# A change to a kernel

A Trainium2 kernel in Tile. Each change is traced through the code before it is run; then its result is given, and at the end why.

## The inputs

From the reference program:

~~~python
D_MODEL = 1024
BATCH = 1
SEQ = 1024
DEPTH = 1
MIX_WIDTH = D_MODEL
HGRN_WIDTH = MIX_WIDTH // 2
CONV_WIDTH = MIX_WIDTH - HGRN_WIDTH
HGRN_HEAD_DIM = 128
HGRN_HEADS = HGRN_WIDTH // HGRN_HEAD_DIM
CONV_GROUPS = 4
CONV_GROUP_DIM = CONV_WIDTH // CONV_GROUPS
CONV_TAPS = 3
CHUNK = 64
IN_COLS = 4 * HGRN_WIDTH + 3 * CONV_WIDTH
PEER_HEADS = 8
PEER_NKEYS = 128
PEER_EXPERTS = PEER_NKEYS * PEER_NKEYS
PEER_QDIM = 256
PEER_HALF = PEER_QDIM // 2
PEER_TOPK = 16
TOKEN_BLOCK = 128
EPS = 1e-6
kernel_name = "hymba_hgrn2_shortconv_peer_adaln"
_drawn_inputs = setup_inputs
def setup_inputs(seed: int = 0) -> dict:
    key = jax.random.key(seed)
    ks = jax.random.split(key, 17)
    f32 = jnp.float32
    D = D_MODEL
    return {
        "x": jax.random.normal(ks[0], (BATCH, SEQ, D), f32),
        "c": jax.random.normal(ks[1], (BATCH, D), f32),
        "w_ada": jax.random.normal(ks[2], (DEPTH, D, 6 * D), f32) * (0.5 * D ** -0.5),
        "b_ada": jax.random.normal(ks[3], (DEPTH, 6 * D), f32) * 0.02,
        "norm1_w": 1.0 + 0.02 * jax.random.normal(ks[4], (DEPTH, D), f32),
        "w_in": jax.random.normal(ks[5], (DEPTH, D, IN_COLS), f32) * D ** -0.5,
        "hgrn_lb_logits": jax.random.normal(ks[6], (DEPTH + 1, HGRN_WIDTH), f32) * 0.5,
        "hgrn_onorm_w": 1.0 + 0.02 * jax.random.normal(ks[7], (DEPTH, HGRN_WIDTH), f32),
        "conv_w": jax.random.normal(ks[8], (DEPTH, CONV_TAPS, CONV_WIDTH), f32) * CONV_TAPS ** -0.5,
        "conv_onorm_w": 1.0 + 0.02 * jax.random.normal(ks[9], (DEPTH, CONV_WIDTH), f32),
        "w_out": jax.random.normal(ks[10], (DEPTH, MIX_WIDTH, D), f32) * MIX_WIDTH ** -0.5,
        "norm2_w": 1.0 + 0.02 * jax.random.normal(ks[11], (DEPTH, D), f32),
        "peer_w_query": jax.random.normal(ks[12], (DEPTH, D, PEER_HEADS * PEER_QDIM), f32) * D ** -0.5,
        "peer_sub_keys": jax.random.normal(ks[13], (DEPTH, PEER_HEADS, 2, PEER_NKEYS, PEER_HALF), f32) * PEER_HALF ** -0.5,
        "peer_u": jax.random.normal(ks[14], (DEPTH, PEER_EXPERTS, D), f32) * D ** -0.5,
        "peer_v": jax.random.normal(ks[15], (DEPTH, PEER_EXPERTS, D), f32),
        "final_norm_w": 1.0 + 0.02 * jax.random.normal(ks[16], (D,), f32),
    }
def setup_inputs(seed=0):
    import zlib
    import numpy as np
    out = dict(_drawn_inputs(seed))
    spreads = {}
    factors = {'norm1_w': 3.2,
     'hgrn_onorm_w': 51.003,
     'conv_onorm_w': 117.301,
     'final_norm_w': 26.598,
     'norm2_w': 22.288}
    for name, (base, spread) in spreads.items():
        noise = np.random.default_rng([zlib.crc32(name.encode()), seed]).standard_normal(out[name].shape)
        drawn = base * np.exp(spread * noise) if base else spread * noise
        out[name] = __import__('jax').numpy.asarray(drawn.astype(out[name].dtype))
    for name, factor in factors.items():
        out[name] = (out[name] * factor).astype(out[name].dtype)
    return out
~~~

## The kernel

This version passes the check below. Parts that the changes do not touch are left out, as marked.

~~~python
from contextlib import ExitStack
import concourse.bass as bass
import concourse.tile as tile
from concourse import mybir
from concourse.bass import IndirectOffsetOnAxis
F32 = mybir.dt.float32
F32R = mybir.dt.float32r
F16 = mybir.dt.float16
BF16 = mybir.dt.bfloat16
I32 = mybir.dt.int32
U32 = mybir.dt.uint32
AF = mybir.ActivationFunctionType
OP = mybir.AluOpType
AX = mybir.AxisListType
PSUM = bass.MemoryType.PSUM
DRAM = bass.MemoryType.DRAM
P = 128
S = 1024
DM = 1024
KC = DM // P
assert DM == 4 ** 5
HS = S // 2
HT = HS // P
NH = 4
EPS = 1e-6
HEADS = 8
TOPK = 16
NK = 128
NEG = -3.0e38
TD = 640
REST = S - TD
SPL = [(0, 320), (320, 320)]
DT = -(-TD // P)
WT = [min(P, TD - t * P) for t in range(DT)]
GG = [(t, min(P, REST - t)) for t in range(0, REST, P)]
NG = len(GG)
FULL = REST // P
assert REST % P == 0 and TD % P == 0
SB = 3
GB = 4
TG = 64 if TD % 64 == 0 else 32
NTG = TD // TG
GSCALE = 2.0 ** 15
EARLY = 40
EARLIES = [b for b in range(NK) if b % 3 == 1][:EARLY]
SLOTS = SB + 2
ROWS = 4
TB = 8
NE = 3.6
NF = 2.1
MID = 1
WL = 3
WS = SLOTS + 2
VS = SLOTS + 2
WB = 2
WJ = 0
PAIRS = [(0, 2), (2, 4)]
VORDER = [(0, 1), (2, 3), (4,)]
FIXED = (1, 3, 4)
RB = 0.15
RD = 0.0
DG = 2
MODS = [(), (2,), (4,), (3,)]
MH = 8
MQ = 4
MB = 4
ROWSEC = [(0, 1), (), (), ()]
WARM = 12
PK = 6
NL = 3
PQ = 2
FILLS = [6, 5, 5, 4]
WI = 5
WH = 3
WA = 1
RE = 0.1
RF = 0.0
RG = 0.5
RATES = {"B": RB, "D": RD, "E": RE, "F": RF, "G": RG}
SPREAD = 0.97
LENS = [TOPK // (a + 1) for a in range(TOPK)]
STARTS = [sum(LENS[:a]) for a in range(TOPK + 1)]
NCAND = STARTS[-1]
def bcast_rows(ap, n=P):
    return bass.AP(tensor=ap.tensor, offset=ap.offset, ap=[[0, n]] + [list(d) for d in ap.ap])
def dup(w):
    return P // w if P % w == 0 else 1
def build(tc, A, out, dbg=None):
    nc = tc.nc
    V, C, G, T, SY = nc.vector, nc.scalar, nc.gpsimd, nc.tensor, nc.sync
    dbg = dbg or {}
    def pool(st, name, bufs=1, side="left", space=None):
        kw = {} if space is None else {"space": space}
        if space is DRAM:
            return st.enter_context(tc.tile_pool(name=name, bufs=bufs, **kw))
        if space is PSUM:
            return st.enter_context(tc.tile_pool(name=name, bufs=bufs, reuse_waits="tile", **kw))
        return st.enter_context(tc.tile_pool(name=name, bufs=bufs, side=side, reuse_waits="tile", **kw))
    def split(hi, lo, src):
        C.activation(hi, src, AF.Copy)
        V.tensor_tensor(lo, src, hi.bitcast(F32), op=OP.subtract)
    def raw_tile(pl, shape, name, lb):
        return pl.tile(shape, F32R, name=name + "l", bufs=lb).bitcast(F32)
    def halves_of(pl, raw, shape, name, lb, hb):
        hi = pl.tile(shape, F32R, name=name + "h", bufs=hb)
        lo = pl.tile(shape, F32R, name=name + "l", bufs=lb)
        split(hi, lo, raw)
        return hi, lo
    def rsqrt(r, v, tmp, e=0):
        V.tensor_scalar(tmp.bitcast(I32), v.bitcast(I32), 1, None, op0=OP.logical_shift_right)
        V.tensor_scalar(r.bitcast(I32), tmp.bitcast(I32), -1.0, float(0x5F3759DF + (e << 23)), op0=OP.mult, op1=OP.add)
        V.tensor_scalar(v, v, -0.5 / 4 ** e, None, op0=OP.mult)
        for _ in range(3):
            if len(v.shape) == 2 and v.shape[1] == 1:
                V.scalar_tensor_tensor(tmp, r, v, r, op0=OP.mult, op1=OP.mult)
            else:
                V.tensor_tensor(tmp, r, r, op=OP.mult)
                V.tensor_tensor(tmp, tmp, v, op=OP.mult)
            V.scalar_tensor_tensor(r, tmp, 1.5, r, op0=OP.add, op1=OP.mult)
    root = ExitStack()
    with root:
        scratch = pool(root, "scratch", space=DRAM)
        x1d = scratch.tile([S, DM], F32, name="x1d")
        h2d = scratch.tile([max(REST, 1), DM], F32, name="h2d")
        gd = scratch.tile([NK // GB, P, NTG, GB, TG], F32, name="gd")
        ged = scratch.tile([max(len(EARLIES), 1), P, TD], F32, name="ged")
        scd = scratch.tile([FULL * P, 16, P], F32, name="scd")
        g2d = scratch.tile([1, DM], F32, name="g2d")
        consts = pool(root, "consts")
        steps = [P // dup(w) for _, w in GG]
        idx = consts.tile([P, sum(steps)], I32, name="idx")
        gkg = consts.tile([P, sum(steps)], F32, name="gkg")
        def small(name, shape, src):
            a = consts.tile(shape, F32, name=name)
            SY.dma_start(a, A[src])
            return a
        stQ = ExitStack()
        h2p = pool(stQ, "h2dense", side="right")
        h2 = {(k, n): h2p.tile([P, TD], F32R, name=f"h2{n}{k}") for k in range(KC) for n in "hl"}
        total = FULL * (16 * 1.0 + 1.5 + 8 * 0.7 + 4.0 + 7.0) + sum(P // dup(w) * 2.34 for _, w in GG) + 2.0
        bg = {"back": None, "spent": 0.0, "due": 0.0}
        def advance(cost):
            if bg["back"] is None:
                return
            bg["due"] += cost
            while bg["spent"] < bg["due"]:
                bg["spent"] += next(bg["back"], 1e9)
        up = pool(stQ, "up", side="right")
        convs = [12 + i for i in range(12)]
        fills = [[3 * h + 3, 3 * h + 4] if h < NH - 1 else [] for h in range(NH)]
        for h, n in enumerate(FILLS):
            fills[h] += [3 * h + 2] if h < NH - 2 else []
            while len(fills[h]) < n:
                fills[h].append(convs.pop(0))
        assert not convs
        fills = [[("win", i) for i in f] for f in fills]
        mixes = [("win", 0), ("win", 1)] + sum(fills, []) + [("win", 3 * NH - 4), ("win", 3 * NH - 1)]
        queries = [("wq", hp) for hp in range(16)]
        order = mixes + (queries if NG else []) + mixes + queries
        order += [("uT", b) for b in EARLIES] + [("uT", b) for b in range(NK) if b not in EARLIES]
        raws, halves = {}, {}
        taken = [0]
        extra, deep = {}, set()
        def fetch(n):
            if n < len(order) and n not in raws:
                src, i = order[n]
                raws[n] = raw_tile(up, [P, KC, P], "w", WL)
                SY.dma_start(raws[n], A[src][i])
        def halve(n):
            if n < len(order) and n not in halves:
                fetch(n)
                if n in extra:
                    halves[n] = halves_of(extra[n], raws[n], [P, KC, P], "wx", 1, 1)
                else:
                    halves[n] = halves_of(up, raws[n], [P, KC, P], "w", WL, 2)
        def deepen(pl, first, n, every):
            for i in range(n):
                if i % every == every - 1:
                    extra[first + i] = pl
                if 0 < i < n - 1:
                    deep.add(first + i)
        def reach(n):
            return 2 if n in deep else 1
        def stationary(src, i):
            n = taken[0]
            assert order[n] == (src, i), (order[n], src, i)
            taken[0] += 1
            for m in range(n, n + reach(n)):
                halve(m)
            fetch(n + reach(n))
            return halves[n]
        def ahead():
            n = taken[0]
            for m in range(n, n + reach(n)):
                halve(m)
            fetch(n + reach(n))
        stF = ExitStack()
        keep = pool(stF, "keep")
        gate1 = keep.tile([P, DM], F32, name="gate1")
        def rows4(pl, name, dt, cols):
            t = pl.tile([P, HT * DM], F32R, name=name, bufs=1)
            t = t if dt == F32R else t.bitcast(dt)
            v = t.rearrange("p (a b) -> p a b", b=cols)
            return [v[:, i] for i in range(HT * DM // cols)]
        vt = keep.tile([P, HT, 512], F32, name="vt")
        carry = keep.tile([P, NH, P], F32, name="carry")
        ucarry = keep.tile([P, 4, 2], F32, name="ucarry")
        V.memset(ucarry, 0.0)
        psB = pool(stF, "psB", space=PSUM)
        def bank(name):
            return psB.tile([P, 512], F32, name=name, bufs={"pp": 4, "ps": 2, "po": 2}[name])
# ... lines 212 to 215 left out
        def load_x(xs, half):
            for t in range(HT):
                r = half * HS + t * P
                SY.dma_start(xs[t], A["x"][r:r + P])
        ct = small("ct", [P, KC], "ct")
        xs = rows4(xsp, "xs", F32, DM)
        cs = consts.tile([P, KC], F32, name="cs")
        C.activation(cs, ct, AF.Sigmoid)
        V.tensor_tensor(cs, cs, ct, op=OP.mult)
        jp = consts.tile([P, P], I32, name="jp")
        G.iota(jp, pattern=[[1, P]], base=0, channel_multiplier=-1)
        ident = consts.tile([P, P], F32, name="ident")
        V.tensor_scalar(ident, jp, 0.0, None, op0=OP.is_equal)
        ones = consts.tile([P, P], F32, name="ones")
        V.memset(ones, 1.0)
        pw = bank("po")
        for _ in range(WARM):
            T.matmul(pw[:, :P], ones, ones, start=True, stop=True)
        modc = consts.tile([P, 6, KC], F32, name="modc")
        a1 = consts.tile([P, KC], F32, name="a1")
        a2 = consts.tile([P, KC], F32, name="a2")
        banks = [bank]
        def mod_cols(sec, acc, j0, n):
            pc = banks[0]("po")
            for j in range(n):
                T.matmul(pc[:, j:j + 1], acc[:, j * P:(j + 1) * P], ones[:, 0:1], start=True, stop=True)
            V.tensor_tensor(modc[:, sec, j0:j0 + n], pc[:, :n], badac[:, sec, j0:j0 + n], op=OP.add)
        def weigh(acc, wa, k, kk):
            if kk == 0:
                V.tensor_scalar(acc, wa[:, k], cs[:, 0:1], None, op0=OP.mult)
            else:
                V.scalar_tensor_tensor(acc, wa[:, k], cs[:, kk:kk + 1], acc, op0=OP.mult, op1=OP.add)
        MW = DM // MQ
        MC = KC // MQ
        def mod_load(sec, d):
            wa = wap.tile([P, KC, MW], F32, name="wah", bufs=MB)
            SY.dma_start(wa, A["wada"][sec, :, :, d * MW:(d + 1) * MW])
            return wa
        def mod_part(sec, wa, d):
            acc = wap.tile([P, MW], F32, name="macch", bufs=2)
            for k in range(KC):
                weigh(acc, wa, k, k)
            mod_cols(sec, acc, d * MC, MC)
        def mod_part_rows(sec, wa, d):
            pr = bank("ps")[:1, :MW]
            for k in range(KC):
                T.matmul(pr, cs[:, k:k + 1], wa[:, k], start=(k == 0), stop=(k == KC - 1))
            row = wap.tile([P, MW], F32, name="mrow", bufs=2)[:1]
            C.activation(row, pr, AF.Copy)
            pc = bank("po")
            for j in range(MC):
                T.matmul(pc[:, j:j + 1], row[:, j * P:(j + 1) * P], ones[:1, :1], start=True, stop=True)
            sl = slice(d * MC, (d + 1) * MC)
            V.tensor_tensor(modc[:, sec, sl], pc[:, :MC], badac[:, sec, sl], op=OP.add)
        def mod_acc(pl, sec):
            acc = pl.tile([P, DM], F32, name="macc", bufs=2)
            for k0 in range(0, KC, 2):
                wa = pl.tile([P, 2, DM], F32, name="wa", bufs=2)
                SY.dma_start(wa, A["wada"][sec, :, k0:k0 + 2])
                for k in range(2):
                    weigh(acc, wa, k, k0 + k)
            return acc
        def mod_row(sec, dst, acc):
            SY.dma_start(dst, bcast_rows(A["badar"][sec]))
            for j in range(2):
                pc = banks[0]("pp")
                sl = slice(j * 512, (j + 1) * 512)
                T.matmul(pc, ones, acc[:, sl], start=True, stop=True)
                V.tensor_tensor(dst[:, sl], pc, dst[:, sl], op=OP.add)
        ss1 = consts.tile([P, 2, HT], F32, name="ss1")
        r1 = consts.tile([P, HT], F32, name="r1")
        tm1 = consts.tile([P, HT], F32, name="tm1")
        def norm1(xs, pl):
            for t in range(HT):
                for j in range(2):
                    sq = pl.tile([P, HS], F32, name="hraw", bufs=2)
                    C.activation(sq, xs[t][:, j * HS:(j + 1) * HS], AF.Square, accum_out=ss1[:, j, t:t + 1])
            V.scalar_tensor_tensor(ss1[:, 0], ss1[:, 0], DM * EPS, ss1[:, 1], op0=OP.add, op1=OP.add)
            rsqrt(r1, ss1[:, 0], tm1, 5)
            for t in range(HT):
                C.activation(xs[t], xs[t], AF.Copy, scale=r1[:, t:t + 1])
        def lnT1(xs, pl, k, h1, onact=False):
            pt = bank("ps")
            for t in range(HT):
                T.transpose(pt[:, t * P:(t + 1) * P], xs[t][:, k * P:(k + 1) * P], ident)
            h = pl.tile([P, HS], F32, name="hraw", bufs=2)
            if k % 2 or onact:
                C.activation(h, pt, AF.Identity, scale=a1[:, k:k + 1], bias=modc[:, 0, k:k + 1])
            else:
                V.tensor_scalar(h, pt, a1[:, k:k + 1], modc[:, 0, k:k + 1], op0=OP.mult, op1=OP.add)
            split(h1[0][k], h1[1][k], h)
        def values(k, pvs, wi, h1):
            for t in range(HT):
                for l, r in ((h1[0][k], wi[0]), (h1[0][k], wi[1]), (h1[1][k], wi[0])):
                    T.matmul(pvs[t], l[:, t * P:(t + 1) * P], r, start=(k == 0 and l is h1[0][k] and r is wi[0]),
                             stop=(k == KC - 1 and l is h1[1][k]))
        def wi_load(pl, k, lb=3, hb=2, ahead=0, wait=[]):
            if k == 0:
                wait.clear()
            for n in range(len(wait) + k, min(k + ahead + 1, KC)):
                wait.append(raw_tile(pl, [P, 512], "wi", lb))
                SY.dma_start(wait[-1], A["wini"][:, n])
            return halves_of(pl, wait.pop(0), [P, 512], "wi", lb, hb)
        badac = small("badac", [P, 6, KC], "badac")
        n1c = small("n1c", [P, KC], "n1c")
        wip = pool(st0, "wip", side="right")
        def mods_part(d, was):
            for sec in range(2):
                (mod_part_rows if sec in ROWSEC[d] else mod_part)(sec, was[sec], d)
            sl = slice(d * MC, (d + 1) * MC)
            V.scalar_tensor_tensor(a1[:, sl], modc[:, 1, sl], 1.0, n1c[:, sl], op0=OP.add, op1=OP.mult)
# ... lines 327 to 346 left out
        onw = consts.tile([P, 8], F32, name="onw")
        SY.dma_start(onw[:, :4], A["onh"])
        SY.dma_start(onw[:, 4:], A["onc"])
        lb = consts.tile([P, NH], F32, name="lb")
        oml = consts.tile([P, NH], F32, name="oml")
        lbe = consts.tile([P, 2, NH], F32, name="lbe")
        lbm = consts.tile([P, NH], F32, name="lbm")
# ... lines 354 to 361 left out
        lbc = consts.tile([P, NH], F32, name="lbc")
        V.tensor_scalar(lbc, lb, 2.0 ** -60, None, op0=OP.max)
        pi = consts.tile([P, 1], I32, name="pi")
        G.iota(pi, pattern=[[1, 1]], base=0, channel_multiplier=1)
        sel = consts.tile([P, 63], F32, name="sel")
        V.memset(sel, 0.0)
        V.memset(sel[:, 31:32], 1.0)
        idr = consts.tile([32, 32], F32R, name="idr")
        V.tensor_copy(idr, ident[:32, :32])
        stT = ExitStack()
        iota16i = pool(stT, "tmp").tile([P, TOPK, HEADS], I32, name="iota16i")
        G.iota(iota16i, pattern=[[1, TOPK], [0, HEADS]], base=0, channel_multiplier=0)
        iota16 = consts.tile([P, TOPK, HEADS], BF16, name="iota16")
        V.tensor_copy(iota16, iota16i)
        stT.close()
        def mixing(half, mods, h1, og):
# ... lines 378 to 398 left out
            stats = hw.tile([32, P], F32, name="stats")
            first = [True]
            def group_sums(g, sq):
                pst = bank("pp")
                for c in range(HT):
                    r = g * HT + c
                    T.matmul(pst[:32, :P], sel[:, 31 - r:63 - r], sq[:, c * P:(c + 1) * P],
                             start=(c == 0), stop=(c == HT - 1))
                if first[0]:
                    V.tensor_copy(stats, pst[:32, :P])
                    first[0] = False
                else:
                    V.tensor_tensor(stats, stats, pst[:32, :P], op=OP.add)
            def group_stats(g, src):
                sq = hw.tile([P, HS], F32, name="sq", bufs=2)
                C.activation(sq, src, AF.Square)
                pend.append(lambda: group_sums(g, sq))
            kks, bs_, qs, qes, sss = {}, {}, {}, {}, {}
            def f_block(h):
                pf = proj(3 * h)
                kk = kks[h] = hg.tile([P, HS], F32, name="kk", bufs=2)
                C.activation(kk, pf, AF.Sigmoid, scale=-1.0)
                C.activation(kk, kk, AF.Copy, scale=oml[:, h:h + 1])
                lf = hg.tile([P, HS], F32, name="qe")
                C.activation(lf, pf, AF.Sigmoid)
                C.activation(lf, lf, AF.Ln, scale=oml[:, h:h + 1], bias=lbc[:, h:h + 1])
                b = bs_[h] = hg.tile([P, HT, P], F32, name="b", bufs=2)
                for c in range(HT):
                    V.tensor_tensor_scan(b[:, c], ones, lf[:, c * P:(c + 1) * P], 0.0, op0=OP.mult, op1=OP.add)
            def q_block(h):
                pq = proj(3 * h + 1)
                qs[h] = hg.tile([P, HS], F32, name="q", bufs=2)
                C.activation(qs[h], pq, AF.Copy)
            def g_block(h, late=False):
                pg = proj(3 * h + 2)
                sg = hw.tile([P, HS], F32, name="sq", bufs=2) if late else og[h]
                C.activation(sg, pg, AF.Sigmoid)
                V.tensor_tensor(sg, sg, pg, op=OP.mult)
                if late:
                    V.tensor_tensor(og[h], og[h], sg, op=OP.mult)
            cc = {}
            def c_block(g):
                pc = proj(12 + 3 * g)
                cc[g] = hw.tile([P, HS], F32, name="cc", bufs=1)
                C.activation(cc[g], pc, AF.Copy)
            def x_block(g):
                px = proj(13 + 3 * g)
                u = hw.tile([P, HS + 2], F32, name="u", bufs=1)
                V.tensor_copy(u[:, :2], ucarry[:, g])
                V.tensor_tensor(u[:, 2:HS + 2], cc[g], px, op=OP.mult)
                V.tensor_copy(ucarry[:, g], u[:, HS:HS + 2])
                y = og[4 + g]
                V.tensor_scalar(y, u[:, 2:HS + 2], cw[:, 2, g:g + 1], None, op0=OP.mult)
                V.scalar_tensor_tensor(y, u[:, 1:HS + 1], cw[:, 1, g:g + 1], y, op0=OP.mult, op1=OP.add)
                V.scalar_tensor_tensor(y, u[:, :HS], cw[:, 0, g:g + 1], y, op0=OP.mult, op1=OP.add)
            def b_block(g):
                pb = proj(14 + 3 * g)
                y = og[4 + g]
                V.tensor_tensor(y, y, pb, op=OP.mult)
                group_stats(4 + g, y)
            f_block(0)
            q_block(0)
            masks = [hg.tile([P, P], I32, name=f"mask{i}") for i in range(8)]
            kd0 = hg.tile([P, HT, P], F32, name="kd")
# ... lines 463 to 471 left out
            sT = hg.tile([P, HT, P], F32, name="sT")
            V.memset(sT, 0.0)
            def hgrn(h):
                kk, b, q = kks[h], bs_[h], qs[h]
                bf = b.rearrange("p c t -> p (c t)")
                def diagonal(X, Y):
                    ps_ = bank("ps").rearrange("p (c t) -> p c t", t=P)
                    for c in range(HT):
                        cs_ = slice(c * P, (c + 1) * P)
                        T.matmul(ps_[:, c], X[:, cs_], Y[:, cs_], start=True, stop=True)
                    V.copy_predicated(sT, masks[7][:, None, :].to_broadcast([P, HT, P]), ps_)
                    advance(0.9 * RATES["B"])
                def level(l, X):
                    L = 1 << l
# ... lines 486 to 499 left out
                def states():
                    n = HT if half == 0 else HT - 1
                    kd = hg.tile([P, HT, P], F32, name="kd")
# ... lines 503 to 505 left out
                    qe = qes[h] = hg.tile([P, HS], F32, name="qe")
                    C.activation(qe, bf, AF.Exp)
                    V.tensor_tensor(qe, qe, q, op=OP.mult)
                    el = hg.tile([P, HT, 1], F32, name="el", bufs=2)
# ... lines 510 to 518 left out
                    Ss = sss[h] = hg.tile([P, HT, P], F32, name="Ss")
# ... lines 520 to 530 left out
                for l in range(6, -1, -1):
                    if l == 3:
                        yield from states()
                    L = 1 << l
                    X = hw.tile([P, HS], F32, name="X", bufs=3)
# ... lines 536 to 560 left out
            def block(n):
                if n < 12:
                    (f_block, q_block, g_block)[n % 3](n // 3)
                else:
                    (c_block, x_block, b_block)[n % 3]((n - 12) // 3)
# ... lines 566 to 579 left out
            rs = hw.tile([32, P], F32, name="rs")
            tms = hw.tile([32, P], F32, name="tms")
            rsqrt(rs, stats, tms)
            rsh = keep.tile([32, P], F32R, name="rsh")
            rsl = keep.tile([32, P], F32R, name="rsl")
# ... lines 585 to 603 left out
        ssd = consts.tile([P, 2, HT], F32, name="ssd")
        rd = consts.tile([P, HT], F32, name="rd")
        tmd = consts.tile([P, HT], F32, name="tmd")
        def w_out(yp, wop, half, og, finish, between=None, after=None):
            yh, yl = (rows4(yp, n, F32R, HS) for n in ("yh", "yl"))
            woh, wol = (rows4(keep, n, F32R, 512) for n in ("h1h", "h1l"))
            def residual(j, t, pm):
                sl = slice(j * 512, (j + 1) * 512)
                xt = wop.tile([P, 512], F32, name="xt" if half else "hT", bufs=2)
                r = half * HS + t * P
                SY.dma_start(xt, A["x"][r:r + P, sl])
                V.tensor_tensor(x1[:, t, sl], pm, gate1[:, sl], op=OP.mult)
                V.tensor_tensor(x1[:, t, sl], x1[:, t, sl], xt, op=OP.add)
                sq = xt if half else wop.tile([P, 512], F32, name="hraw", bufs=2)
                C.activation(sq, x1[:, t, sl], AF.Square, accum_out=ssd[:, j, t:t + 1])
            def products(pm, k, t):
                for l, r in ((yh[k], woh[k]), (yh[k], wol[k]), (yl[k], woh[k])):
                    T.matmul(pm, l[:, t * P:(t + 1) * P], r, start=(k == 0 and l is yh[k] and r is woh[k]),
                             stop=(k == KC - 1 and l is yl[k]))
            def load(j, k):
                raw = wop.tile([P, 512], F32, name="woraw", bufs=2)
                SY.dma_start(raw, A["wout"][k * P:(k + 1) * P, j * 512:(j + 1) * 512])
                split(woh[k], wol[k], raw)
# ... lines 627 to 641 left out
            x1 = keep.tile([P, HT * DM], F32R, name="og", bufs=1).bitcast(F32).rearrange("p (t d) -> p t d", d=DM)
# ... lines 643 to 669 left out
        def norm2(wop, half, x1, hg2):
            o = REST if half == 0 else 0
            c0 = half * HS - REST + o
            for k in range(KC):
# ... lines 674 to 676 left out
                h = wop.tile([P, 512], F32, name="hT", bufs=2)
# ... lines 678 to 697 left out
        def norm2_part(wop, rows, t0, t1):
# ... lines 699 to 701 left out
            for k0 in range(0, KC, m):
                pt = bank("pp").rearrange("p (a b) -> p a b", b=n)
                h = wop.tile([P, 512], F32, name="hT", bufs=2).rearrange("p (a b) -> p a b", b=n)
# ... lines 705 to 715 left out
        def mod_fill(sec, pl):
            acc = mod_acc(pl, sec)
            if sec == 2:
                mod_row(2, gate1, acc)
            else:
                mod_cols(sec, acc, 0, KC)
                if sec == 5:
                    g2 = pl.tile([P, DM], F32, name="g2row")
                    mod_row(5, g2, acc)
                    SY.dma_start(g2d, g2[0:1])
# ... lines 726 to 751 left out
        for _ in n2:
            pass
        stD.close()
        def query(pl, hp, hs, spl, tiles, new_pq, new_sc, sink, n):
            wh, wl = stationary("wq", hp)
            qT = pl.tile([P, n], F32, name="qT", bufs=2)
# ... lines 758 to 769 left out
            def score():
                for j in range(0, len(tiles), 3):
                    sc = new_sc().rearrange("p (c e) -> p c e", e=P)
                    part = list(enumerate(tiles[j:j + 3]))
                    for i, (o, w) in part:
                        T.matmul(sc[:w, i], qT[:, o:o + w], keysT[0][:, hp], start=True, stop=True)
                    for i, (o, w) in part:
                        sink(hp, j + i, w, sc[:w, i])
# ... lines 778 to 781 left out
        qg = pool(stE, "qg", side="right")
        deepen(qg, len(mixes), 16, DG)
        keysT[0] = qg.tile([P, 16, P], F32, name="keysT")
        SY.dma_start(keysT[0], A["keysT"])
        sgs = {}
        def sink_gather(hp, g, w, sc):
            if hp % 2 == 0 and g == 0:
                sgs[0] = qg.tile([P, FULL, 2, P], F32, name="sg", bufs=2)
            s_ = sgs[0]
            C.activation(s_[:w, g, hp % 2], sc, AF.Copy)
            if hp % 2:
                o = GG[g][0]
                C.dma_start(scd[o:o + w, hp - 1:hp + 1], s_[:w, g])
# ... lines 795 to 799 left out
        def top16(pl, vals, n, tsv, tiv):
            w = vals.shape[0]
            s2 = pl.tile([P, P], F32, name="s2", bufs=2)[:w, :n]
            V.max(tsv[:, 0:8], vals)
            V.max_index(tiv[:, 0:8], tsv[:, 0:8], vals)
            V.match_replace(s2, tsv[:, 0:8], vals, NEG)
            V.max(tsv[:, 8:16], s2)
            V.max_index(tiv[:, 8:16], tsv[:, 8:16], s2)
        def candidates(new, top, ts, bs, bp):
            w = ts.shape[0]
            tsv = ts.rearrange("p (h c) a -> p h c a", c=2)
            cand = new("cand", [HEADS, NCAND], F32)
            a = 0
            while a < TOPK:
                n = LENS[a]
                e = a
                while e < TOPK and LENS[e] == n:
                    e += 1
                m = e - a
                V.tensor_tensor(cand[:, :, STARTS[a]:STARTS[e]].rearrange("p h (m n) -> p h m n", n=n),
                                tsv[:, :, 0, a:e, None].to_broadcast([w, HEADS, m, n]),
                                tsv[:, :, 1, None, :n].to_broadcast([w, HEADS, m, n]), op=OP.add)
                a = e
            yield 1.5
            for h in range(HEADS):
                top(cand[:, h], NCAND, bs[:, h], bp[:, h])
                yield 0.7
        def softmax(new, bs, gk_):
            w, n = bs.shape[:2]
            be = new("be", [n, HEADS, TOPK], F32)
            V.tensor_tensor(be, bs, bs[:, :, :, 0:1].to_broadcast([w, n, HEADS, TOPK]), op=OP.subtract)
            C.activation(be, be, AF.Exp)
            sm = new("sm", [n, HEADS, 1], F32)
            V.tensor_reduce(sm, be, axis=AX.X, op=OP.add)
            V.reciprocal(sm, sm)
            V.tensor_tensor(gk_.rearrange("p n k h -> p n h k"), be, sm.to_broadcast([w, n, HEADS, TOPK]), op=OP.mult)
        def digits(new, bp):
            n = bp.shape[1]
            pf = new("pf", [n, TOPK, HEADS], BF16)
            V.tensor_copy(pf, bp.rearrange("p n h k -> p n k h"))
            code = new("code", [n, TOPK, HEADS], BF16)
            tmp = new("ctmp", [n, TOPK, HEADS], BF16)
            V.tensor_copy(code, pf)
            for r in range(2, 9):
                V.tensor_scalar(tmp, pf, float(STARTS[r]), float(TOPK - LENS[r - 1]), op0=OP.is_ge, op1=OP.mult)
                V.tensor_tensor(code, code, tmp, op=OP.add)
            V.tensor_scalar(tmp, pf, float(-STARTS[8]), 0.0, op0=OP.add, op1=OP.max)
            V.tensor_scalar(tmp, tmp, float(TOPK - 1), None, op0=OP.mult)
            V.tensor_tensor(code, code, tmp, op=OP.add)
            ci = new("ci", [n, TOPK, HEADS], I32)
            V.tensor_copy(ci, code)
            ai = new("ai", [n, TOPK, HEADS], I32)
            V.tensor_scalar(ai, ci, 4, None, op0=OP.logical_shift_right)
            V.tensor_scalar(ci, ci, 15, None, op0=OP.bitwise_and)
            V.tensor_copy(pf, ai)
            V.tensor_copy(code, ci)
            return pf, code
        def pick(new, ab, ti, dst):
            w = ti.shape[0]
            tib = new("tib", [2, TOPK, HEADS], BF16)
            V.tensor_copy(tib, ti.rearrange("p (h c) a -> p c a h", c=2))
            sh = [w, TOPK, TOPK, HEADS]
            for c in range(2):
                oh = new("oh", [TOPK, TOPK, HEADS], BF16)
                V.tensor_tensor(oh, ab[c][:, :, None, :].to_broadcast(sh),
                                iota16[:w, None, :, :].to_broadcast(sh), op=OP.is_equal)
                V.tensor_tensor(oh, oh, tib[:, c, None, :, :].to_broadcast(sh), op=OP.mult)
                n = TOPK // 2
                while n > 1:
                    V.tensor_tensor(oh[:, :, :n], oh[:, :, :n], oh[:, :, n:2 * n], op=OP.add)
                    n //= 2
                V.tensor_tensor(dst[c], oh[:, :, 0], oh[:, :, 1], op=OP.add)
                yield 3.5
        def norm_store(pl, o, w, parts, fw, r, sq, queue=None):
            sf = pl.tile([P, 4], F32, name="sf", bufs=3)[:w]
            for j in range(2):
                C.activation(sq[:w], parts[j], AF.Square, accum_out=sf[:, j:j + 1])
            V.scalar_tensor_tensor(sf[:, 0:1], sf[:, 0:1], DM * EPS, sf[:, 1:2], op0=OP.add, op1=OP.add)
            rsqrt(sf[:, 2:3], sf[:, 0:1], sf[:, 3:4], 5)
            for j in range(2):
                sl = slice(j * 512, j * 512 + 512)
                V.scalar_tensor_tensor(r[:w, sl], parts[j], sf[:, 2:3], fw[:w, sl], op0=OP.mult, op1=OP.mult)
            (queue or SY).dma_start(out[o:o + w], r[:w])
        gp = pool(stQ, "gp", side="right")
        WORDS = {F32: 1, I32: 1, U32: 1, BF16: 2}
        def grow(n=P):
            return gp.tile([P, DM], F32, name="grow_", bufs=ROWS)[:n]
        taken_rows = [0]
        def background():
            for g in range(FULL):
                arenas = {a: [gp.tile([P, DM], F32, name=a, bufs=1), 0] for a in ("hx", "gacc", "more")}
                def new(name, shape, dt):
                    k = WORDS[dt]
                    size = 1
                    for d in shape:
                        size *= d
                    words = -(-size // k)
                    if name == "oh":
                        t = grow()
                        pos = 0
                    else:
                        ar = next(a for a in arenas.values() if a[1] + words <= a[0].shape[1])
                        t, pos = ar
                        ar[1] += words
                    t = t[:, pos:pos + words]
                    t = t if dt == F32 else t.bitcast(dt)
                    if len(shape) == 3:
                        return t.rearrange("p (a b c) -> p a b c", b=shape[1], c=shape[2])
                    return t.rearrange("p (a b) -> p a b", b=shape[1])
                ts_ = new("ts", [16, TOPK], F32)
                ti_ = new("ti", [16, TOPK], U32)
                for hp in range(16):
                    if hp % 4 == 0:
# ... lines 913 to 915 left out
                    yield 1.0
                i1_, i2_, gk_ = (new(a, [TOPK, HEADS], F32) for a in ("i1", "i2", "gk"))
                bs_ = new("bs", [1, HEADS, TOPK], F32)
                bp_ = new("bp", [1, HEADS, TOPK], U32)
                yield from candidates(new, lambda v, m, a, b: top16(gp, v, m, a, b), ts_, bs_[:, 0], bp_[:, 0])
                softmax(new, bs_, gk_[:, None])
                ab_ = digits(new, bp_)
                yield 4.0
                yield from pick(new, [a[:, 0] for a in ab_], ti_, [i1_, i2_])
                i1f, i2f, gkf = (a.rearrange("p k h -> p (k h)") for a in (i1_, i2_, gk_))
                sl = slice(sum(steps[:g]), sum(steps[:g + 1]))
                V.scalar_tensor_tensor(idx[:, sl], i1f, float(NK), i2f, op0=OP.mult, op1=OP.add)
                V.tensor_copy(gkg[:, sl], gkf)
            for g, (o, w) in enumerate(GG):
                c_ = dup(w)
                n, st_ = w * c_, P // c_
                GR = min(32, st_)
                s0 = sum(steps[:g])
                hx = gp.tile([P, DM], F32, name="hx", bufs=1)[:n]
                for c in range(c_):
                    G.dma_start(hx[c * w:(c + 1) * w], h2d[o:o + w])
                ac = gp.tile([P, DM], F32, name="gacc", bufs=1)[:n]
                aw = gp.tile([P, P], F32, name="aw", bufs=2)[:n]
                def row(src, j):
                    taken_rows[0] += 1
                    r = grow(n) if taken_rows[0] % (ROWS + 1) else gp.tile([P, DM], F32, name="more", bufs=1)[:n]
                    G.indirect_dma_start(out=r, out_offset=None, in_=src,
                                         in_offset=IndirectOffsetOnAxis(ap=idx[:n, s0 + j:s0 + j + 1], axis=0))
                    return r
                def vstep(j):
                    r = row(A["v"], j)
                    if j == 0:
                        V.tensor_scalar(ac, r, aw[:, 0:1], None, op0=OP.mult)
                    else:
                        tc.keep_in_program_order(
                            V.scalar_tensor_tensor(ac, r, aw[:, j:j + 1], ac, op0=OP.mult, op1=OP.add))
# ... lines 952 to 968 left out
                x1 = gp.tile([P, DM], F32, name="hx", bufs=1)
# ... lines 970 to 985 left out
        def after(t, rows):
            for t0, t1 in PAIRS:
                if t1 == t + 1:
                    norm2_part(wop, rows, t0, t1)
        w_out(wop, wop, 1, og, finish, after=after)
# ... lines 991 to 993 left out
        def u_steps(b, ge):
            uh, ul = stationary("uT", b)
            for o, n in SPL:
                pa = psU.tile([P, 512], F32, name="pa", bufs=2)
# ... lines 998 to 1007 left out
        def early_blocks():
            for e, b in enumerate(EARLIES):
                ge = fp.tile([P, TD], F32, name="ge", bufs=2)
                yield from u_steps(b, ge)
                C.dma_start(ged[e], ge)
        early = early_blocks()
        def u_early(blocks, rate):
            left = blocks * 3.0 * KC * TD
            while left > 0:
                c = next(early, None)
                if c is None:
                    return False
                left -= c
                advance(c / 2400.0 * RATES[rate])
            return True
        stF = ExitStack()
        fp = pool(stF, "fp")
        deepen(fp, len(order) - NK, len(EARLIES), 3)
        i1 = fp.tile([P, DT, TOPK, HEADS], F32, name="i1")
        i2 = fp.tile([P, DT, TOPK, HEADS], F32, name="i2")
        gk = fp.tile([P, DT, TOPK, HEADS], F32, name="gk")
        stE = ExitStack()
        qp = pool(stE, "qp")
        psE = pool(stE, "psE", space=PSUM)
        keysT[0] = qp.tile([P, 16, P], F32, name="keysT")
        SY.dma_start(keysT[0], A["keysT"])
        ts = qp.tile([P, DT, 16, TOPK], F32, name="ts")
        ti = qp.tile([P, DT, 16, TOPK], U32, name="ti")
        def sink_dense(hp, t, w, sc):
            top16(qp, sc, P, ts[:w, t, hp], ti[:w, t, hp])
        for hp in range(16):
            if hp == MH:
                banks[0] = lambda name: psE.tile([P, 512], F32, name="sc", bufs=3)
                mod_fill(5, qp)
            query(qp, hp, h2, SPL, [(t * P, P) for t in range(DT)], lambda: psE.tile([P, 512], F32, name="pq", bufs=3),
                  lambda: psE.tile([P, 512], F32, name="sc", bufs=3), sink_dense, DT * P)
            advance(7.0 * RATES["E"])
        scores.pop()()
        def new(name, shape, dt):
            return qp.tile([P] + shape, dt, name=name, bufs=1)
        fill = [0.0, 0.0]
        def early_along(steps_):
            for c in steps_:
                fill[0] += c * NE / 26.0
                if fill[0] - fill[1] > 0.25:
                    u_early(fill[0] - fill[1], "E")
                    fill[1] = fill[0]
        bs = new("bs", [DT, HEADS, TOPK], F32)
        bp = new("bp", [DT, HEADS, TOPK], U32)
        for t in range(DT):
            early_along(candidates(new, lambda v, m, a, b: top16(qp, v, m, a, b), ts[:, t], bs[:, t], bp[:, t]))
        softmax(new, bs, gk)
        ab = digits(new, bp)
        early_along([8.0])
        for t in range(DT):
            early_along(pick(new, [a[:, t] for a in ab], ti[:, t], [i1[:, t], i2[:, t]]))
# ... lines 1064 to 1066 left out
        ri = ff.tile([P, 3, P], I32, name="di", bufs=1)[:, :2].rearrange("p a b -> p (a b)")
        ri = ri.rearrange("p (a b) -> p a b", b=2)
        G.iota(ri, pattern=[[1, P], [0, 2]], base=0, channel_multiplier=0)
        ramp = ff.tile([P, P, 2], F16, name="ramp")
        V.tensor_copy(ramp, ri)
        def indices(t):
            w = WT[t]
            pt = psF.tile([P, 3, P], F32, name="pt", bufs=1)
            for j, src in enumerate((i1, i2, gk)):
                T.transpose(pt[:, j, :w], src[:w, t].rearrange("p k h -> p (k h)"), ident[:w, :w])
            iT = ff.tile([P, P], F16, name="iT", bufs=2)[:, :w]
            C.activation(iT, pt[:, 0, :w], AF.Copy)
            di = ff.tile([P, 3, P], I32, name="di", bufs=1)[:, :, :w]
# ... lines 1080 to 1082 left out
            dh = ff.tile([P, 2, P], F16, name="dh", bufs=2)[:, :, :w]
            V.tensor_copy(dh, di[:, 1:3])
            gT = ff.tile([P, P], F32, name="gT", bufs=1)[:, :w]
            C.activation(gT, pt[:, 2, :w], AF.Copy, scale=GSCALE)
            g2 = ff.tile([P, 2, P], F16, name="g2", bufs=2)[:, :, :w]
            V.tensor_copy(g2[:, 0], gT)
            V.tensor_tensor(g2[:, 1], gT, g2[:, 0], op=OP.subtract)
            return iT, dh, g2
        def pairs(ap):
            return ap.rearrange("p (g e) -> p g e", e=2)
        ready = {0: indices(0)}
        def gates(t):
            w = WT[t]
            iT, dh, g2 = ready.pop(t)
            for q4 in range(w // TG):
                tk = slice(q4 * TG, (q4 + 1) * TG)
                def hot(src, n, name):
                    sh = [P, TG // 2, n, 2]
                    o = ff.tile(sh, F16, name=name, bufs=1)
                    V.tensor_tensor(o, pairs(src[:, tk])[:, :, None, :].to_broadcast(sh),
                                    ramp[:, None, :n].to_broadcast(sh), op=OP.is_equal)
                    return o
                lo = hot(dh[:, 1], 16, "lo")
                hi = hot(dh[:, 0], 8, "hi")
                gh = []
                for r in range(2):
                    o = hi if r else ff.tile([P, TG // 2, 8, 2], F16, name="gh", bufs=1)
                    V.tensor_tensor(o, hi, pairs(g2[:, r, tk])[:, :, None, :].to_broadcast([P, TG // 2, 8, 2]), op=OP.mult)
                    gh.append(o)
                stg = ff.tile([P, NK, TG], F32, name="stg", bufs=2)
                for qb in range(TG // TB):
                    sl = slice(qb * TB // 2, (qb + 1) * TB // 2)
                    sh = [P, TB // 2, P, 2]
                    O1 = ff.tile(sh, F16, name="O1", bufs=2)
                    V.tensor_tensor(O1, pairs(iT[:, tk])[:, sl, None, :].to_broadcast(sh),
                                    ramp[:, None].to_broadcast(sh), op=OP.is_equal)
                    sh = [P, TB // 2, 8, 16, 2]
                    Ps = []
                    for r in range(2):
                        Pr = ff.tile([P, TB // 2, P, 2], F16, name=f"P{r}", bufs=2)
                        V.tensor_tensor(Pr.rearrange("p g (a b) e -> p g a b e", b=16),
                                        gh[r][:, sl, :, None, :].to_broadcast(sh),
                                        lo[:, sl, None, :, :].to_broadcast(sh), op=OP.mult)
                        Ps.append(Pr)
                    for hf in range(TB // 4):
                        pg = psF.tile([P, 512], F32, name="pg", bufs=5).rearrange("p (t i) -> p t i", i=P)
# ... lines 1129 to 1134 left out
                        C.activation(stg[:, :, o:o + 4], pg.rearrange("p t i -> p i t"), AF.Copy, scale=1.0 / GSCALE)
                    if q4 == w // TG - 1 and qb == PQ and t + 1 < DT:
                        ready[t + 1] = indices(t + 1)
                    advance(TB * 0.107 * RATES["F"])
                    u_early(NF * TB / TG, "F")
                C.dma_start(gd[:, :, (t * P) // TG + q4].rearrange("g p b t -> p g b t"),
                            stg.rearrange("p (g b) t -> p g b t", b=GB))
        for t in range(DT):
            gates(t)
        while u_early(1.0, "G"):
# ... lines 1145 to 1149 left out
        accs = {t: mp.tile([P, DM], F32, name=f"acc{t}") for t in range(DT) if t not in FIXED}
        fixed = {t: psM.tile([P, DM], F32, name=f"pacc{t}", bufs=1) for t in FIXED}
# ... lines 1152 to 1154 left out
        def along(columns):
            advance(columns * per_column)
# ... lines 1157 to 1159 left out
        def g_load(q):
            gs[q] = mp.tile([P, NTG, GB, TG], F32, name="gsb", bufs=2)
            SY.dma_start(gs[q], gd[q])
        def w_step(b, ge):
            gv = ge.rearrange("p (n t) -> p n t", t=TG)
            V.tensor_tensor(gv, gv, gs[b // GB][:, :, b % GB], op=OP.mult)
            Ws[b] = halves_of(mp, ge, [P, TD], "W", WS, SLOTS)
        def v_load(b):
            raw = raw_tile(mp, [P, DM], "v", VS)
            SY.dma_start(raw, A["v"][b * P:(b + 1) * P])
            Vs[b] = halves_of(mp, raw, [P, DM], "v", VS, SLOTS)
        def v_phase(b0, b1):
            last = b1 == NK
            sums = {}
            def products(t, j):
                fx = t in fixed
                js = slice(j * 512, (j + 1) * 512)
                pv = fixed[t][:, js] if fx else psU.tile([P, 512], F32, name="pa", bufs=2)
# ... lines 1178 to 1227 left out
        for _ in bg["back"] or ():
# ... lines 1229 to 1235 left out
        sq = mp.tile([P, DM], F32R, name="vh", bufs=SLOTS)[:, :512].bitcast(F32)
        x1s, rs = [], []
        for t in range(DT):
            n = ("wl", "wh")[t % 2]
            x1 = up.tile([P, KC, P], F32R, name=n, bufs={"wl": WL, "wh": 2}[n]).rearrange("p k e -> p (k e)").bitcast(F32)
            SY.dma_start(x1, x1d[REST + t * P:REST + (t + 1) * P])
            x1s.append(x1)
            rs.append(grow() if t < 2 else gp.tile([P, DM], F32, name=("hx", "gacc", "more")[t - 2], bufs=1))
# ... lines 1244 to 1253 left out
    order = []
# ... lines 1255 to 1281 left out
def kernel(**inputs):
# ... lines 1283 to 1287 left out
    A = {n: nc.dram_tensor("in_" + n, a.shape, mybir.dt.from_np(a.dtype), kind="ExternalInput").ap()
         for n, a in arrays.items()}
    out = nc.dram_tensor("out", (S, DM), F32, kind="ExternalOutput").ap()
# ... lines 1291 to 1295 left out
~~~

## The check

Each version is built for the chip and then run in the instruction-level simulator with its race detector on. The run must end, and the outputs must be finite and agree with the reference within bounds. A version can fail by a data race, a semaphore race, a deadlock, NaN or inf, wrong values, a read of memory that it has not written, or a refusal by the build. The simulator fills memory that was never written with NaN and refuses most reads of bytes that still belong to an earlier tile. Tile gives a tile its slot at its first write; tiles of one tag take their slots in the order in which the code first writes them, while other ready work may be reordered; a deadlock over slots is found when the kernel is built.

## Change 1, to the kernel above

~~~diff
--- before.py
+++ after.py
@@ -47,6 +47,7 @@
 ROWS = 4
 TB = 8
 NE = 3.6
+PE_ = 9
 NF = 2.1
 MID = 1
 WL = 3
@@ -96,15 +97,15 @@
         if space is PSUM:
             return st.enter_context(tc.tile_pool(name=name, bufs=bufs, reuse_waits="tile", **kw))
         return st.enter_context(tc.tile_pool(name=name, bufs=bufs, side=side, reuse_waits="tile", **kw))
-    def split(hi, lo, src):
+    def split(hi, lo, src, eng=None):
         C.activation(hi, src, AF.Copy)
-        V.tensor_tensor(lo, src, hi.bitcast(F32), op=OP.subtract)
+        (eng or V).tensor_tensor(lo, src, hi.bitcast(F32), op=OP.subtract)
     def raw_tile(pl, shape, name, lb):
         return pl.tile(shape, F32R, name=name + "l", bufs=lb).bitcast(F32)
-    def halves_of(pl, raw, shape, name, lb, hb):
+    def halves_of(pl, raw, shape, name, lb, hb, eng=None):
         hi = pl.tile(shape, F32R, name=name + "h", bufs=hb)
         lo = pl.tile(shape, F32R, name=name + "l", bufs=lb)
-        split(hi, lo, raw)
+        split(hi, lo, raw, eng)
         return hi, lo
     def rsqrt(r, v, tmp, e=0):
         V.tensor_scalar(tmp.bitcast(I32), v.bitcast(I32), 1, None, op0=OP.logical_shift_right)
@@ -169,10 +170,11 @@
         def halve(n):
             if n < len(order) and n not in halves:
                 fetch(n)
+                eng = G if 0 <= n - (len(order) - NK - 16) < 16 + PE_ else None
                 if n in extra:
-                    halves[n] = halves_of(extra[n], raws[n], [P, KC, P], "wx", 1, 1)
+                    halves[n] = halves_of(extra[n], raws[n], [P, KC, P], "wx", 1, 1, eng)
                 else:
-                    halves[n] = halves_of(up, raws[n], [P, KC, P], "w", WL, 2)
+                    halves[n] = halves_of(up, raws[n], [P, KC, P], "w", WL, 2, eng)
         def deepen(pl, first, n, every):
             for i in range(n):
                 if i % every == every - 1:
@@ -854,21 +856,21 @@
             V.tensor_copy(pf, ai)
             V.tensor_copy(code, ci)
             return pf, code
-        def pick(new, ab, ti, dst):
+        def pick(new, ab, ti, dst, eng=V):
             w = ti.shape[0]
             tib = new("tib", [2, TOPK, HEADS], BF16)
-            V.tensor_copy(tib, ti.rearrange("p (h c) a -> p c a h", c=2))
+            eng.tensor_copy(tib, ti.rearrange("p (h c) a -> p c a h", c=2))
             sh = [w, TOPK, TOPK, HEADS]
             for c in range(2):
                 oh = new("oh", [TOPK, TOPK, HEADS], BF16)
-                V.tensor_tensor(oh, ab[c][:, :, None, :].to_broadcast(sh),
+                eng.tensor_tensor(oh, ab[c][:, :, None, :].to_broadcast(sh),
                                 iota16[:w, None, :, :].to_broadcast(sh), op=OP.is_equal)
-                V.tensor_tensor(oh, oh, tib[:, c, None, :, :].to_broadcast(sh), op=OP.mult)
+                eng.tensor_tensor(oh, oh, tib[:, c, None, :, :].to_broadcast(sh), op=OP.mult)
                 n = TOPK // 2
                 while n > 1:
-                    V.tensor_tensor(oh[:, :, :n], oh[:, :, :n], oh[:, :, n:2 * n], op=OP.add)
+                    eng.tensor_tensor(oh[:, :, :n], oh[:, :, :n], oh[:, :, n:2 * n], op=OP.add)
                     n //= 2
-                V.tensor_tensor(dst[c], oh[:, :, 0], oh[:, :, 1], op=OP.add)
+                eng.tensor_tensor(dst[c], oh[:, :, 0], oh[:, :, 1], op=OP.add)
                 yield 3.5
         def norm_store(pl, o, w, parts, fw, r, sq, queue=None):
             sf = pl.tile([P, 4], F32, name="sf", bufs=3)[:w]
@@ -1056,11 +1058,12 @@
         bp = new("bp", [DT, HEADS, TOPK], U32)
         for t in range(DT):
             early_along(candidates(new, lambda v, m, a, b: top16(qp, v, m, a, b), ts[:, t], bs[:, t], bp[:, t]))
+            ab = digits(new, bp[:, t:t + 1])
+            early_along([2.0])
+            for _ in pick(new, [a[:, 0] for a in ab], ti[:, t], [i1[:, t], i2[:, t]], G):
+                pass
         softmax(new, bs, gk)
-        ab = digits(new, bp)
-        early_along([8.0])
-        for t in range(DT):
-            early_along(pick(new, [a[:, t] for a in ab], ti[:, t], [i1[:, t], i2[:, t]]))
+        early_along([3.0])
         stE.close()
         ff = pool(stF, "ff")
         psF = pool(stF, "psF", space=PSUM)
~~~

### Trace

1. The diff in order.
 - `PE_ = 9` is a new module constant.
 - `split` and `halves_of` gain `eng`, which moves only the subtraction writing `lo` (tags such as "wl", "wxl").
 - `halve` passes `G` for a window of `n`; this touches tags "wl", "wh" in `up` and "wxl", "wxh" in the extra pool.
 - `pick` gains `eng=V`, covering "tib", "oh" and the destinations.
 - In the dense routing part, `digits` and `pick` move into the loop over `t`, with `pick` on `G`. `digits` takes `bp[:, t:t + 1]`, so "pf", "code", "ctmp", "ci", "ai" shrink from DT=5 to 1. `softmax` comes after the loop, and the `early_along` amounts change. No PSUM tag or explicit semaphore is altered.

2. The window. `order` ends with `mixes + queries`, then 128 "uT" entries. `len(order) - NK - 16` is therefore the first dense "wq" entry, and 16 + 9 = 25 entries follow: 16 dense queries and early uT numbers 0 to 8. The first n gives 0 and selects G; uT number 8 gives 24 and selects G; uT number 9 gives 25 and selects None. The first query weight may be halved one step ahead, during the last mixing block, since `ahead()` runs `halve(m)` from `taken[0]`. By then `raws[n]` exists, because `halve` calls `fetch(n)` first. The inner `order` has its full length before any call.

3. Operands of the moved subtraction. `src` is `raws[n]`, an SBUF tile bitcast to F32. `hi.bitcast(F32)` is SBUF and `lo` is SBUF F32R. Does any of them sit in PSUM, which GpSimd cannot reach? `raw_tile` uses `up`, and the extra pool is `fp` for these entries; both are made without `space`. Placement is legal. Elementwise `tensor_tensor` exists on GpSimd. The Trainium skill does not say whether GpSimd may write an F32R output. No printed line establishes that case: the printed `G` instructions are iota (I32), F32 loads and indirect DMAs. This stays a build risk. Numerically, whether `lo` is rounded or kept fuller, hi + lo still represents the weight at least as well as on V.

4. Slots of "wl" (WL=3) and "wh" (2). For entry n: the raw tile is first written by SY, hi by C, lo by G. The lo slot needs a release among the three. With one entry in use (its lo), one being halved (raw and lo), the count is 3, as before. Then the fetched raw of the next entry waits for a raw to be released, and that release depends on C and G finishing the split. The tag order of first writes follows the code regardless of engine. For extra entries "wxl" has one buffer, and `deepen(fp, ..., 3)` picks every third entry; its lo is released after that block's matmuls, before the next extra. Does G introduce a new cycle? G also carries gathers: `row` needs a `grow` slot freed by an earlier V multiply-add, and that depends on an earlier gather, never on a later split. Each edge points backward in the code, so no loop of waits forms.

5. Does something besides G's completion guard `lo` readers? The matmuls on T read `ul` or `wl`, an access that Tile tracks; the wait moves to G's semaphore. The raw reader on G is tracked for the slot's reuse by the next DMA. The Pool caution on consecutive instructions applies to a core reading partitions of another. In `split`, each partition reads itself, so that hazard does not apply.

6. `digits(new, bp[:, t:t + 1])`. Shape is [P, 1, HEADS, TOPK]; `n = bp.shape[1]` = 1, so all temporaries are [P, 1, 16, 8]. At t=0, `candidates` with `top16` has written `bs[:, 0]` and `bp[:, 0]` for all 8 heads before the call, since `early_along` exhausts the generator. At t=2 the slice is 2:3, at t=4 it is 4:5; DT=5. All five slices are written before being read. `a[:, 0]` indexes the sole entry, giving [P, 16, 8] as `a[:, t]` did.

7. Buffers with bufs=1 across trips. At t=0 `pick` on G reads pf and code. At t=1 `digits` asks for a new "pf" and "code", whose first write on V must wait for G's two `is_equal` reads. G's reads wait on V's `digits` of t=0, already earlier. Nothing of `pick` at t=0 needs t=1. "oh" is taken twice per pick: c=1 waits for the last add of c=0 on G. "tib" at t+1 waits for c=1's multiply. All of these close in code order. Could the returned `ab` be read after its slot is reused? The last value of `ab` is not used after the loop: `softmax(new, bs, gk)` takes other tiles. No stale read is found.

8. `pick` on G, trip c=0. `eng.tensor_copy(tib, ti...)` converts U32 indices below 128 to BF16, exact. `is_equal` takes [P,16,16,8] views with a zero step, three free dims per operand. The multiply reads `tib[:, c, None]`. The halving adds go n=8, 4, 2, each writing `oh[:, :, :n]` from `oh[:, :, :n]` and `oh[:, :, n:2 * n]`: the first input coincides with the output and the second is disjoint. The final add takes slots 0 and 1 to F32. Exactly one of 16 terms is nonzero, so BF16 sums are exact. All operands (`iota16` in consts, pf, code, ti, tib, oh, i1, i2) are SBUF. Each partition only reads its own bytes, so the Pool cross-core caution is again not met. The add is not all one 32-bit integer dtype; the fp32 path serves it.

9. The background caller of `pick` passes no `eng` and keeps V. Its `new` places "oh" in `grow()` rows; nothing there changes.

10. `softmax` after the loop reads `bs` over all five t, complete by then, and writes `gk`. It shares no tag with `digits` ("be", "sm"). i1 and i2 are read later in `indices` by `T.transpose`, with G as tracked writer. `stE.close()` frees qp while G may still be reading ts/ti/oh; releases depend on all accessors, so the next pool's tiles on those bytes wait for G.

11. Pacing. Before: 5·7.1 + 8 + 5·7 = 78.5 units, about 10.9 early blocks. Now: 35.5 + 10 + 3 = 48.5 units, about 6.7. Are missing blocks lost? `gates` calls `u_early(..., "F")` and `while u_early(1.0, "G")` runs the generator to its end, so all 40 are stored to `ged`. Work from `advance` is similarly caught by `for _ in bg["back"] or ()`. `background`, `u_steps` and `indices` are partly left out; nothing printed ties them to how many blocks came early.

12. Space only falls: five digit buffers shrink fivefold and no tag is added.

13. Weighing. No race, cycle, stale byte or value change follows from the steps. The riskiest new access is the GpSimd write of the F32R `lo` tile, closed for memory and ordering by `up` and `fp` being SBUF pools with tracked accesses, though open as a dtype rule at the build. Next comes G's hold on single-buffer "pf"/"code", closed by every wait pointing back in the code. The forecast is a pass, with a build refusal as the main alternative.

Verdict before the run: it passes the check (chance of passing: 82 in 100).

### Result

The version was refused by the build.

~~~text
AssertionError: tensor_tensor on nc.gpsimd: is_equal with in0 dt.bfloat16, in1 dt.bfloat16 and out dt.bfloat16 has no Pool-engine datapath: with a floating-point out the Pool engine runs only pow, or add, subtract and mult on floating-point inputs (neuron-cc: NCC_IBIR766 "the Pool engine only supports pow/add/subtract/mult for float TensorTensor", or NCC_IXCG966 / NCC_IXCG083 when in0 is a 32- or 64-bit integer); use nc.vector.tensor_tensor
  line 1295, in kernel: build(tc, A, out)
  line 1063, in build: for _ in pick(new, [a[:, 0] for a in ab], ti[:, t], [i1[:, t], i2[:, t]], G):
  line 866, in pick: eng.tensor_tensor(oh, ab[c][:, :, None, :].to_broadcast(sh),
~~~

## Trying a fix

The message refuses tensor_tensor on nc.gpsimd for is_equal with BF16 inputs and a BF16 output: with a floating-point output the Pool engine runs only pow, add, subtract and mult. Its line 866 is the comparison that writes "oh" in pick. Line 1063 is the dense call, which passes G; the change set this off by turning V.tensor_tensor into eng.tensor_tensor there. Step 8 of the trace listed this is_equal but never asked whether the engine has the operation. The repair supplies an engine that runs this `tensor_tensor` compare, so this one line returns to V. In pick, the mult, the halving adds and the final add all take BF16 inputs, and split uses subtract on floats; these are permitted operations and stay on G, as does the copy into "tib", built before line 866.

~~~diff
--- before.py
+++ after.py
@@ -864,5 +864,5 @@
             for c in range(2):
                 oh = new("oh", [TOPK, TOPK, HEADS], BF16)
-                eng.tensor_tensor(oh, ab[c][:, :, None, :].to_broadcast(sh),
+                V.tensor_tensor(oh, ab[c][:, :, None, :].to_broadcast(sh),
                                 iota16[:w, None, :, :].to_broadcast(sh), op=OP.is_equal)
                 eng.tensor_tensor(oh, oh, tib[:, c, None, :, :].to_broadcast(sh), op=OP.mult)
~~~

The comparison runs on V again, and every tensor_tensor left on G is a float add, subtract or mult. New handoffs appear: G's multiply waits for V's "oh", and V's next "oh" waits for G's final add; both point backward in the code and Tile tracks them. No space changes. The remaining risk is a second refusal or value fault hidden so far, such as G's write of the F32R "lo" tiles. A pass is likely. Chance of passing: 84 in 100.

The patched version passed the check.

The run confirms that the comparison on `V` clears the refusal and that no second fault was hidden; it shows nothing of a chip, since the patched version was not run on one. The patch cures the fault for the check. It gives up only the comparison on `G`, and adds handoffs between `V` and `G` over "oh". The forecast's "every tensor_tensor left on G" was read from printed lines. No other printed place needs mending.

## Why change 1 failed

The deciding rule comes from the message: on the Pool engine the legality of a `tensor_tensor` goes by its `op` and dtypes. A `tensor_tensor` compare with a floating-point output is outside what that engine runs, so the build stops while it creates the instruction. Slots, order and values play no part. Before the change the engine was written out as `V`, and that choice protected the line.

On a chip. The build refuses this version, so no program exists and nothing reaches a chip.

The trace in hindsight. Step 8 went wrong: it checked the shape, memory and values of the compare, but not the op against the engine. Step 3's "Elementwise `tensor_tensor` exists on GpSimd" treated the instruction as legal whatever its `op`, and step 13 then named only the F32R output as open. The printed line shows `op=OP.is_equal`. No printed `G` instruction of the passing kernel is a `tensor_tensor`, so the op had no precedent and needed its own check.

The F32R doubt is settled for the check: the build reached `pick` after the dense queries, whose `lo` subtractions on `G` had been accepted, and the patched version keeps them and passed.

Two smaller slips. Step 8's "Exactly one of 16 terms is nonzero" should be at most one, since the chosen index can be 0. Step 10 has `G` reading `ts`, but `pick` does not read it.

To carry over. When a `tensor_tensor` moves from `nc.vector` to `nc.gpsimd`, check each call's `op` together with its input and output dtypes, not only the instruction name and memory. By the message, a floating-point out allows only pow, or add, subtract and mult on floating-point inputs, so a compare such as `is_equal` is refused.
